# A change to a kernel

A Trainium2 kernel in raw Bass. Each change is traced through the code before it is run; then its result is given, and at the end why.

## The inputs

From the reference program:

~~~python
D_MODEL = 1024
BATCH = 1
SEQ = 256
DEPTH = 2
D_CONV_A = 512
CONV_A_WIDTH = 3
D_CONV_B = 512
CONV_B_WIDTH = 31
N_HEADS = 16
HEAD_DIM = 64
D_ATTN = N_HEADS * HEAD_DIM
BLOCK_Q = 128
N_GROUPS = 4
EXPERTS_PER_GROUP = 8
N_EXPERTS = N_GROUPS * EXPERTS_PER_GROUP
TOP_K = 2
D_EXPERT = 512
ROW_CHUNK = 256
LN_EPS = 1e-5
DEEPNORM_ALPHA = (2 * DEPTH) ** 0.25
DEEPNORM_BETA = (8 * DEPTH) ** -0.25
N_EVEN = (DEPTH + 1) // 2
N_ODD = DEPTH // 2
D_IN_EVEN = 3 * D_CONV_A + 2 * D_CONV_B
D_MIX_EVEN = D_CONV_A + D_CONV_B
RMS_EPS = 1e-6
ROPE_THETA = 500000.0
SSD_HEAD_DIM = 64
SSD_D_INNER = D_MODEL
SSD_HEADS = SSD_D_INNER // SSD_HEAD_DIM
SSD_GROUPS = 4
SSD_D_STATE = 128
SSD_CONV = 4
SSD_CHUNK = 256
SSD_CONV_DIM = SSD_D_INNER + 2 * SSD_GROUPS * SSD_D_STATE
DIL_PAIRS = ((128, 1), (512, 4), (2048, 16))
DIL_HEAD_DIM = 64
DIL_HEADS_PER_GROUP = 8
DIL_HEADS = DIL_HEADS_PER_GROUP * len(DIL_PAIRS)
DIL_QKV = DIL_HEADS * DIL_HEAD_DIM
MOBA_HEAD_DIM = 64
def setup_inputs(seed=0):
    out = dict(first_inputs(seed))
    for name, value in second_inputs(seed + 1).items():
        if name != "x":
            out[name + "_2"] = value
    return out
def setup_inputs(seed=0):
    import zlib
    import numpy as np
    out = dict(_drawn_inputs(seed))
    spreads = {}
    factors = {'even_conv_b_bias': 3.97,
     'even_norm_b_b': 7.411,
     'router_group_b': 8.0,
     'router_expert_b': 6.291,
     'even_conv_b_2': 6.188,
     'even_q_norm_2': 8.0,
     'even_k_norm_2': 8.0,
     'odd_norm_w_2': 5.751,
     'odd_q_norm_2': 8.0,
     'odd_k_norm_2': 8.0}
    for name, (base, spread) in spreads.items():
        noise = np.random.default_rng([zlib.crc32(name.encode()), seed]).standard_normal(out[name].shape)
        drawn = base * np.exp(spread * noise) if base else spread * noise
        out[name] = jnp.asarray(drawn.astype(out[name].dtype))
    for name, factor in factors.items():
        out[name] = (out[name] * factor).astype(out[name].dtype)
    return out
~~~

## The kernel

This version passes the check below. Parts that the changes do not touch are left out, as marked.

~~~python
from contextlib import ExitStack
import numpy as np
import concourse.bass as bass
from concourse import mybir
F32 = mybir.dt.float32
I32 = mybir.dt.int32
ALU = mybir.AluOpType
ACT = mybir.ActivationFunctionType
AX = mybir.AxisListType.X
P = 128
TOK = 256
D = 1024
# ... lines 13 to 16 left out
EXPERTS, GROUPS, PER_GROUP = 32, 4, 8
QUAD = 4
QUADS = EXPERTS // QUAD
SLOTS = P // QUAD
ROUNDS = TOK // SLOTS
SPINS = 4
# ... lines 23 to 25 left out
QUAD_CHUNKS = 3 * QUAD
SB_HEADS = 16
SB_PAIRS = SB_HEADS // 2
SSD_HEADS = 16
CONV_A, CONV_B = 3, 31
DIAG_TAPS = 7
VECTOR_TAPS = CONV_B - DIAG_TAPS
TAPS_BEFORE_A = 17
HEAD_COLS = 384
RING = 6
SLOT_WORDS = 4096
EXTRA = (6, 7, 8, 9)
# ... lines 38 to 43 stand in the diff
SSD_BANKS = (4, 5, 2, 3)
STICK_OUT = (6, 4)
TURNS = ["x0", "x1", "x2", "x3", "h4", "qk0", "qk1", "qk2", "h5", "qk3", "qk4"]
TURN = {name: n for n, name in enumerate(TURNS)}
def layout(items):
    at, out = 0, {}
# ... lines 50 to 53 left out
CONST, CONST_WORDS = layout([
    ("ident", P), ("alpha", P), ("upto", P), ("ones", P), ("before", P), ("from_on", P),
    ("mean", P), ("iota", SLOTS), ("rev8", 8), ("rev4", 4),
    ("stick_add", HEAD_COLS), ("ssd_add", HEAD_COLS), ("att_add", 4 * HEAD_COLS),
    ("cos", 16), ("sin", 16)])
PARAM, PARAM_WORDS = layout([
# ... lines 60 to 66 stand in the diff
    c = np.zeros((P, CONST_WORDS), np.float32)
    def put(name, value, at=0):
        a, b = CONST[name]
        value = np.asarray(value, np.float32)
# ... lines 71 to 101 left out
def build(nc, a, out, first=0, last=5):
    on = range(first, last + 1)
# ... lines 104 to 106 left out
    base, at = {}, 0
    for n in on:
        base[n] = at
# ... lines 110 to 114 left out
    with ctx:
# ... lines 116 to 118 left out
        def sem(name):
            if name not in sems:
                sems[name] = ctx.enter_context(nc.semaphore(name))
            return sems[name]
# ... lines 123 to 130 left out
        ps = ctx.enter_context(nc.psum_tensor("ps", [P, 8, 512], F32))
        def bank(b):
            return ps[:, b, :]
        def C(name):
            return con[:, CONST[name][0]:CONST[name][1]]
        def Q(name):
            return par[:, PARAM[name][0]:PARAM[name][1]]
        class Region:
            def __init__(self, at=0, whole=None, size=ARENA):
                self.at, self.whole, self.size = at, arena if whole is None else whole, size
            def __call__(self, words, pattern=None, **dims):
                v = self.whole[:, self.at:self.at + words]
                self.at += words
                assert self.at <= self.size, self.at
                return v.rearrange(pattern, **dims) if pattern else v
        ident, ones = C("ident"), C("ones")
        x = x_w[:, :].rearrange("p (t c) -> p t c", t=2)
        xT = xT_w.rearrange("p (k t) -> p k t", k=KT)
        lnr = ln_w.rearrange("p (r c) -> p r c", r=2)
# ... lines 150 to 152 left out
        slot4 = [ring[:, s * SLOT_WORDS:(s + 1) * SLOT_WORDS].rearrange("p (k n) -> p k n", k=4)
# ... lines 154 to 156 left out
        mv = sm(4, "p (t s) -> p t s", t=2)
        rstd = sm(2, "p (t s) -> p t s", t=2)
# ... lines 159 to 164 left out
        picked = sm(64, "p (t g j) -> p t g j", t=2, g=4)
# ... lines 166 to 174 left out
        wt32 = sm(64, "p (t n) -> p t n", t=2)
# ... lines 176 to 183 left out
        ln_in = sem("ln_in")
        w_in = [sem(f"w_in{s}") for s in range(RING)]
        chunk_done = sem("chunk_done")
# ... lines 187 to 190 left out
        def slot(g):
            return seq[g] % RING
        def arrive(eng, g):
            eng.wait_ge(w_in[slot(g)], 16 * (seq[g] // RING + 1))
        def wait_x(eng, stage, tiles=(0, 1)):
            for t in tiles:
                if stage == first:
                    eng.wait_ge(x_in, 32)
                else:
                    eng.wait_ge(x_ready[t], stage - first)
        def out_no(stage):
            return sum(n not in (MOE0, MOE1) for n in on if n <= stage)
        class Steps:
# ... lines 204 to 213 left out
            def run(self, ins):
                self.add(ins)
# ... lines 216 to 230 stand in the diff
        sg = r(2 * P, "p (b c) -> p b c", b=2)
        hid = r(2 * P, "p (b c) -> p b c", b=2)
# ... lines 233 to 248 stand in the diff
        ss_z = r(8 * TOK, "p (m t) -> p m t", m=8)
        ss_pad = r(2 * 4 * (TOK + 3), "p (b m t) -> p b m t", b=2, m=4)
        ss_x = r(2 * D, "p (t c) -> p t c", t=2)
        ss_cb = r(4 * HEAD_COLS, "p (g c) -> p g c", g=4)
# ... lines 253 to 261 left out
        def sq_words(n):
            at = 3072 if n == 0 and SSD in on else 4096
# ... lines 264 to 291 left out
        def layer_no(stage):
            return sum(s in on for s in (MOE0, MOE1) if s <= stage)
# ... lines 294 to 305 left out
        def _(sp):
            sp.dma_start(con[:, 0:P], a["constants"][:, 0:P]).then_inc(x_in, 16)
            sp.dma_start(x, a["x"][0].rearrange("(t p) c -> p t c", p=P)).then_inc(x_in, 16)
            def load(g, src):
                if seq[g] >= RING:
                    sp.wait_ge(chunk_done, in_ring[seq[g] - RING] + 1)
                sp.dma_start(slots[slot(g)], src).then_inc(w_in[slot(g)], 16)
            def expert_chunk(layer, quad, j):
                if j < 2 * QUAD:
                    return a["expert_up"][layer, quad * QUAD + j // 2, j % 2]
# ... lines 316 to 328 stand in the diff
                half = SLOT_WORDS // 2
                for j in range(QUAD_CHUNKS - 1):
                    load(b0 + QUAD_CHUNKS + j, expert_chunk(layer, 1, j))
                g = b0 + 2 * QUAD_CHUNKS - 1
                src = expert_chunk(layer, 1, QUAD_CHUNKS - 1)
                sp.wait_ge(chunk_done, in_ring[seq[g] - RING] + 1)
                sp.dma_start(slots[slot(g)][:, 0:half], src[:, 0:half])\
                    .then_inc(w_in[slot(g)], 16)
                sp.dma_start(slots[slot(g)][:, half:], src[:, half:])\
                    .then_inc(sem("m_tail_in"), 16)
                with sp.Fori(2, QUADS) as i:
                    for j in range(QUAD_CHUNKS):
                        b = slot(b0 + QUAD_CHUNKS + j)
                        sp.wait_ge(chunk_done, i * QUAD_CHUNKS + (b0 + j - RING + 1))
# ... lines 343 to 383 left out
        def _(pool):
            step = Steps(pool, "pool_step")
            def rotate(grp, gains):
                mul = ALU.mult
                for w in range(2):
# ... lines 389 to 396 left out
                    gain = gains[:, 64 * w:64 * w + 64].unsqueeze(1).unsqueeze(1)
# ... lines 398 to 410 left out
                    part = rope_words(grp)
# ... lines 412 to 414 left out
                    step.add(pool.tensor_tensor(x1, part[:, 0], part[:, 1], ALU.subtract))
                    step.add(pool.tensor_tensor(x2, part[:, 2], part[:, 3], ALU.add))
                    step.settle()
# ... lines 418 to 431 stand in the diff
                if stage == SSD:
# ... lines 433 to 439 left out
        def _(pe):
# ... lines 441 to 502 left out
            def conv_mixers():
# ... lines 504 to 516 left out
                pe.wait_ge(sem("cv_diag"), 4 * DIAG_TAPS)
                for m in range(4):
                    o = ps[:, 6 + m // 2, (m % 2) * TOK:(m % 2 + 1) * TOK]
                    for k in range(DIAG_TAPS):
                        at = VECTOR_TAPS + k
                        ins = pe.matmul(o, cv_diag[:, m, k, :], cv_gpad[:, m, at:at + TOK],
                                        start=(k == 0), stop=(k == DIAG_TAPS - 1))
                ins.then_inc(sem("cv_tapped"), 1)
                residual(C("alpha"))
                pe.wait_ge(sem("cv_convolved"), 1)
# ... lines 527 to 544 stand in the diff
                    for k in ks:
                        for t in range(2):
                            kk = 4 * half + k
                            ins = pe.matmul(ps[:, 6 + half, k * P:(k + 1) * P],
                                            x[:, t, kk * P:(kk + 1) * P],
                                            pick[:, t].rearrange("p e s -> p (e s)"),
# ... lines 551 to 564 stand in the diff
                        if e >= 2:
                            pe.wait_ge(s("hidden_turned"), i * QUAD + (n2 * QUAD + e - 1))
                        for half in range(2):
                            j = 2 * e + half
                            if e == 0:
                                pe.wait_ge(s("xg_high" if half else "xg_low"), i + (n1 + 1))
                            arrived(pe, i, j)
                            w = chunk_at(j)
                            for k in range(4):
                                for q in range(QUAD):
                                    ins = pe.matmul(
# ... lines 576 to 578 left out
                                        w[:, k, :].rearrange("p (g n) -> p g n", g=2)
                                        [:, :, q * P:(q + 1) * P],
# ... lines 581 to 588 stand in the diff
                        pe.transpose(ps[:, 4 + e % 2, 0:P], hid[:, e % 2, :],
                                     ident).then_inc(s("turning"), 1)
                    for e in range(QUAD):
# ... lines 592 to 594 left out
                    pe.wait_ge(s("weighted"), i + (n2 + 1))
                    pe.wait_ge(s("hidden_turned"), i * QUAD + (n2 * QUAD + QUAD - 1))
                    for t in range(2):
# ... lines 598 to 609 stand in the diff
                        w = chunk_at(2 * QUAD + k)
                        for part in (range(0, 2), range(2, 4)):
                            if part[0] and k == 3:
                                arrived(pe, i, TAIL)
                            for n in range(2):
                                for e in part:
                                    ins = pe.matmul(ps[e * SLOTS:(e + 1) * SLOTS, 6 + n, :],
                                                    hidT[:, e, k * SLOTS:(k + 1) * SLOTS],
                                                    w[:, e, n * 512:(n + 1) * 512],
# ... lines 619 to 625 stand in the diff
                    for t in range(2):
                        for n in range(2):
                            ins = pe.matmul(bank(2 * t + n), back[:, t * P:(t + 1) * P],
                                            yg[:, n * 512:(n + 1) * 512], start=False,
# ... lines 630 to 638 stand in the diff
                def router(t):
                    for k in range(KT):
                        ins = pe.matmul(ps[0:36, 6, t * P:(t + 1) * P], rw[:, layer, k, :],
# ... lines 642 to 669 left out
                pe.matmul(ps[:, 4, TOK:TOK + 32], ones, s32[:, 1, :], start=False, stop=True)\
# ... lines 671 to 680 stand in the diff
                    elif j in EXTRA:
                        if j == EXTRA[0]:
                            eng.wait_ge(sem("m_extra_in"), 16 * (len(EXTRA) - 1) * (layer + 1))
                        elif j == SPARE:
# ... lines 685 to 693 stand in the diff
                    pe.sem_inc(sem(f"m{layer}_more_chunk"), 1)
                    with pe.Fori(0, ROUNDS - 1) as rnd:
                        with pe.If(n - rnd * SLOTS > SLOTS):
                            def more(eng, i, j):
                                if j % RING == 0 and j != TAIL:
                                    eng.wait_ge(sem(f"m{layer}_more_in"),
                                                rnd * (16 * QUAD_CHUNKS * QUADS)
                                                + i * (16 * QUAD_CHUNKS) + 16 * (j + RING))
# ... lines 702 to 707 stand in the diff
                wait_T("x2")
                def quarter(c, q):
# ... lines 710 to 723 left out
                    if q == 3:
                        ins.then_inc(chunk_done, 1)
# ... lines 726 to 743 left out
                        pe.wait_ge(sem("sk_z"), pr)
# ... lines 745 to 753 left out
                    ins.then_inc(sem("sk_scored"), 1)
                def later(pr):
                    pe.wait_ge(sem("sk_sp"), pr + 1)
# ... lines 757 to 763 left out
                    pe.wait_ge(sem("sk_z"), min(pr + 2, SB_PAIRS))
# ... lines 765 to 768 left out
                def mix(pr):
                    pe.wait_ge(sem("sk_a"), pr + 1)
                    pe.wait_ge(sem("sk_taken"), 3 if pr < 4 else 6)
                    if pr:
                        pe.wait_ge(sem("sk_oT"), pr)
# ... lines 774 to 780 stand in the diff
                                          start=True, stop=False, skip_group_check=True)
# ... lines 782 to 785 left out
                    ins.then_inc(sem("sk_o"), 1)
# ... lines 787 to 797 left out
                ins.then_inc(chunk_done, 1)
# ... lines 799 to 883 left out
            def attention(grp, ahead, extra=None):
# ... lines 885 to 917 left out
                def mix(pr):
# ... lines 919 to 1091 left out
        def _(act):
# ... lines 1093 to 1113 left out
            def two_banks(b):
                return ps[:, b:b + 2, :]
            def conv_mixers():
# ... lines 1117 to 1120 left out
                for m in range(4):
                    for k in range(DIAG_TAPS):
                        at = m * CONV_B + VECTOR_TAPS + k
                        act.activation(cv_diag[:, m, k, :], ident, ACT.Copy,
                                       scale=taps[:, at:at + 1]).then_inc(sem("cv_diag"), 1)
# ... lines 1126 to 1129 left out
                act.activation(cv_a.rearrange("p (b m) t -> p b (m t)", b=2), two_banks(4),
                               ACT.Copy).then_inc(sem("cv_a_out"), 1)
# ... lines 1132 to 1135 left out
                for m in range(4):
                    act.activation(cv_mixT[:, 4 + m, :], cv_g[:, m, :], ACT.Silu,
                                   bias=Q("norm_b")[:, m:m + 1], scale=Q("norm_g")[:, m:m + 1])\
                        .then_inc(sem("cv_mixed"), 1)
                roots_table()
                root(1, 0)
                if MOE0 not in on:
                    root(1, 1)
# ... lines 1144 to 1156 stand in the diff
                                       ACT.Copy).then_inc(s("hidden_turned"), 1)
                    for e in range(QUAD):
                        act.wait_ge(chunk, i * QUAD_CHUNKS + (first_chunk + 2 * e + 2))
                        act.activation(sg[:, e % 2, :], ps[:, 4 + e % 2, 0:P],
                                       ACT.Silu).then_inc(s("silu"), 1)
                        if e:
# ... lines 1163 to 1172 stand in the diff
                    act.activation(lgT[0:36, t * P:(t + 1) * P], ps[0:36, 6, t * P:(t + 1) * P],
                                   ACT.Copy).then_inc(sem("lgT_moved"), 1)
# ... lines 1175 to 1180 left out
                act.wait_ge(sem("exp_arg"), 2 * layer_no(stage) - 1)
                act.activation(ge, ge_m, ACT.Exp).then_inc(sem("exp_out"), 1)
                act.wait_ge(sem("exp_arg"), 2 * layer_no(stage))
                act.activation(dexp[:, :, 0], gap, ACT.Exp).then_inc(sem("exp_out"), 1)
                silu_table()
                moe_round("m", layer, chunk_done, base[stage])
                act.wait_ge(sem("m_counted"), layer + 1)
# ... lines 1188 to 1196 left out
            def stick_breaking():
                g = base[STICK]
                move_T("x2", xT)
                def take(c):
                    done(g + c)
                    kind, half = c % 3, c // 3
# ... lines 1203 to 1212 left out
                def log_part(pr):
# ... lines 1214 to 1216 left out
                    act.activation(sk_l[:, pr % 2], sk_l[:, pr % 2], ACT.Ln, bias=ones[:, 0:1])\
                        .then_inc(sem("sk_l"), 1)
# ... lines 1219 to 1222 left out
                for n in range(SB_PAIRS):
                    if n == 1:
                        take(3)
# ... lines 1226 to 1232 stand in the diff
                    if n == 2:
                        take(4)
                    act.wait_ge(sem("sk_o"), n + 1)
# ... lines 1236 to 1241 left out
            def take(grp, kind, g, b=0):
                act.wait_ge(chunk_done, g + 1)
                if kind in "qk":
# ... lines 1245 to 1247 left out
                    act.wait_ge(sem("at_proj"), taken(grp) + (kind == "k") + 1)
                    if grp or kind == "k":
                        act.wait_ge(sem("head_v"), 2 * grp + (kind == "k"))
# ... lines 1251 to 1269 left out
            def attention(grp, out_g, ahead, between=lambda pr: None):
                move_T(qk_turn(grp), at_qkT, 0.125)
                def exps(pr):
# ... lines 1273 to 1276 left out
                    for hh in range(2):
                        for t in range(2):
                            h = 2 * pr + hh
                            c = slice(0, P) if t == 0 else slice(P, HEAD_COLS)
                            act.activation(at_p[:, hh, c], at_sm[:, hh, c], ACT.Exp,
                                           bias=at_nmx[:, t, h:h + 1],
# ... lines 1283 to 1420 left out
        def _(dve):
            step = Steps(dve, "dve_step")
            mul, add, sub, eq = ALU.mult, ALU.add, ALU.subtract, ALU.is_equal
            roots = [0]
            def two_banks(b):
                return ps[:, b:b + 2, :]
# ... lines 1427 to 1440 left out
            def root_parts(o, at=0):
                n = int(np.prod(o.shape[1:]))
                dims = {2: "p (a) -> p a", 3: "p (a b) -> p a b"}[len(o.shape)]
# ... lines 1444 to 1457 left out
                step.run(dve.tensor_tensor(o, y, w, mul))
# ... lines 1459 to 1465 stand in the diff
                    if stage in (MOE0, MOE1):
                        dve.wait_ge(sem("m_scattered"), 2 * QUADS * layer_no(stage) - 1 + t)
                    elif t == 0:
                        dve.wait_ge(tile_out, out_no(stage))
                    else:
                        dve.wait_ge(chunk_done, base[stage] + STAGE_CHUNKS[stage])
                def statistics(t):
                    for n in range(2):
                        step.add(dve.bn_stats(stats[:, t, n, :], bank(at[t] + n)))
                    step.settle()
# ... lines 1476 to 1492 stand in the diff
                centred(0)
                if stage in (MOE0, MOE1):
                    arrived(1)
# ... lines 1496 to 1519 left out
            def conv_mixers():
# ... lines 1521 to 1534 left out
                dve.wait_ge(chunk_done, g + 4)
                dve.wait_ge(sem("cv_a_out"), 1)
                dve.tensor_tensor(cv_apad[:, :, CONV_A - 1:],
                                  two_banks(6).rearrange("p b (m t) -> p (b m) t", m=2),
                                  cv_a, mul).then_inc(sem("cv_av"), 1)
# ... lines 1540 to 1543 left out
                dve.wait_ge(chunk_done, g + 5)
                dve.tensor_tensor(cv_mixT[:, 0:4, :],
                                  two_banks(4).rearrange("p b (m t) -> p (b m) t", m=2),
                                  cv_y, mul).then_inc(sem("cv_ya"), 1)
                dve.wait_ge(sem("cv_tapped"), 1)
# ... lines 1549 to 1559 stand in the diff
                layer_norm(CONV)
# ... lines 1561 to 1569 left out
            dims = [P, 2, QUAD, SLOTS]
            places = C("iota").unsqueeze(1).unsqueeze(1).broadcast_to(dims)
            def pick_four(four):
                rk = rankm[:, :, four].unsqueeze(3).broadcast_to(dims)
                return dve.tensor_tensor(pick, places, rk, eq)
# ... lines 1575 to 1581 stand in the diff
                    dve.wait_ge(s("gathered"), count)
                    dve.tensor_copy(xg[:, 0:4, :], ps[:, 6, :].rearrange("p (k s) -> p k s", k=4))\
                        .then_inc(s("xg_low"), 1)
# ... lines 1585 to 1596 stand in the diff
                            dve.wait_ge(s("turning"), i * QUAD + (n2 * QUAD + e - 1))
# ... lines 1598 to 1606 stand in the diff
                move_T(f"x{stage}", xT, banks=(3,))
                dve.wait_ge(sem("padded"), no)
# ... lines 1609 to 1629 left out
                four = [P, 2, 4, 8]
# ... lines 1631 to 1677 left out
            def stick_breaking():
# ... lines 1679 to 1681 left out
                def masked(pr):
                    dve.wait_ge(sem("sk_scored"), pr + 1)
                    if pr >= 2:
                        dve.wait_ge(sem("sk_d"), 2 * (pr - 1))
                    dve.tensor_tensor(sk_z[:, pr % 2], ps[:, 0:2, 0:HEAD_COLS], later_mask, add)\
                        .then_inc(sem("sk_z"), 1)
                def magnitude(pr):
                    dve.wait_ge(sem("sk_z"), pr + 1)
                    if pr >= 2:
                        dve.wait_ge(sem("sk_sp"), pr - 1)
# ... lines 1692 to 1694 left out
                def soft(pr):
                    dve.wait_ge(sem("sk_l"), pr + 1)
                    if pr >= 2:
                        dve.wait_ge(sem("sk_later"), pr - 1)
                    dve.scalar_tensor_tensor(sk_sp[:, pr % 2], sk_z[:, pr % 2], 0.0,
                                             sk_l[:, pr % 2], ALU.max, add)\
                        .then_inc(sem("sk_sp"), 1)
                def logs(pr):
# ... lines 1703 to 1709 stand in the diff
                    dve.tensor_tensor(w[:, :, TOK:], z[:, :, TOK:], ps[:, 0:2, HEAD_COLS:], sub)\
# ... lines 1711 to 1930 left out
            def block_attention():
# ... lines 1932 to 1942 left out
                def mixed(grp):
# ... lines 1944 to 1947 left out
                    dve.tensor_tensor(o, o, two_banks(4 * grp), mul).then_inc(sem("at_wT_used"), 1)
# ... lines 1949 to 1960 left out
            run = {CONV: conv_mixers, MOE0: lambda: experts(MOE0, 0), STICK: stick_breaking,
                   MOE1: lambda: experts(MOE1, 1), SSD: ssd_dilated, MOBA: block_attention}
            if first != CONV:
# ... lines 1964 to 1970 stand in the diff
    chunks = [by_partition(w_in[:, c:c + 512]) for c in columns]
    chunks += [by_partition(w_out[r:r + 512]) for r in range(0, w_out.shape[0], 512)]
    return np.ascontiguousarray(np.stack(chunks))
# ... lines 1974 to 1989 left out
def small_params(a):
# ... lines 1991 to 2012 left out
    put("a_log", row(a["even_a_log_2"][0]))
# ... lines 2014 to 2019 stand in the diff
    from concourse.bass_utils import run_bass_kernel_spmd
    nc = bacc.Bacc("TRN2", target_bir_lowering=False, num_devices=1)
    host = {k: np.asarray(v) for k, v in inputs.items()}
# ... lines 2023 to 2026 left out
    dram = {name: nc.dram_tensor(f"in_{name}", v.shape, mybir.dt.from_np(v.dtype),
                                 kind="ExternalInput").ap() for name, v in arrays.items()}
# ... lines 2029 to 2033 left out
~~~

## The check

Each version is built for the chip and then run in the instruction-level simulator with its race detector on. The run must end, and the outputs must be finite and agree with the reference within bounds. A version can fail by a data race, a semaphore race, a deadlock, NaN or inf, wrong values, a read of memory that it has not written, or a refusal by the build. The simulator fills memory that was never written with NaN and refuses most reads of bytes that still belong to an earlier tile.

## Change 1, to the kernel above

~~~diff
--- before.py
+++ after.py
@@ -38,6 +38,7 @@
 SPARE = 9
 TAIL = QUAD_CHUNKS
 ARENA = 15800
+SCRATCH = 3328
 STAGE_CHUNKS = [7, QUAD_CHUNKS * QUADS, 8, QUAD_CHUNKS * QUADS, 19, 10]
 BASE = [sum(STAGE_CHUNKS[:n]) for n in range(len(STAGE_CHUNKS))]
 CONV, MOE0, STICK, MOE1, SSD, MOBA = range(6)
@@ -60,7 +61,7 @@
     ("conv_a", 4 * CONV_A), ("conv_b", 4 * CONV_B), ("conv_bb", 4), ("norm_g", 4), ("norm_b", 4),
     ("router_w", 2 * KT * 36), ("router_b", 72), ("dt_w", KT * 16), ("conv2_w", 64),
     ("conv2_b", 16), ("norm4", 8), ("norm5", 8), ("ssd_norm", 8), ("dt_b", 16), ("a_log", 16),
-    ("d_skip", 8), ("qk4", 128), ("qk5", 128)])
+    ("d_skip", 8), ("qk4", 128), ("qk5", 128), ("ln_ffn", TOK)])
 def constants():
     r = np.arange(P)
     row, col = r[:, None], r[None, :]
@@ -216,15 +217,19 @@
                 self.settle()
         r = Region()
         cv_mixT = r(KT * TOK, "p (k t) -> p k t", k=KT)
+        cv_rstd = r(TOK)
+        cv_sq = r(4 * TOK, "p (m t) -> p m t", m=4)
+        assert r.at <= SCRATCH
+        r = Region(SCRATCH)
+        cv_gpad = r(4 * (TOK + CONV_B - 1), "p (m t) -> p m t", m=4)
         cv_sig = r(4 * TOK)
-        cv_gpad = r(4 * (TOK + CONV_B - 1), "p (m t) -> p m t", m=4)
+        cv_apad = r(4 * (TOK + CONV_A - 1), "p (m t) -> p m t", m=4)
+        r = Region(SCRATCH + SLOT_WORDS)
+        cv_diag = r(4 * DIAG_TAPS * P, "p (m k c) -> p m k c", m=4, k=DIAG_TAPS)
+        r = Region(SCRATCH + 2 * SLOT_WORDS)
+        cv_a = r(4 * TOK, "p (m t) -> p m t", m=4)
+        cv_y = r(4 * TOK, "p (m t) -> p m t", m=4)
         cv_g = r(4 * TOK, "p (m t) -> p m t", m=4)
-        cv_sq = r(4 * TOK, "p (m t) -> p m t", m=4)
-        cv_a = r(4 * TOK, "p (m t) -> p m t", m=4)
-        cv_apad = r(4 * (TOK + CONV_A - 1), "p (m t) -> p m t", m=4)
-        cv_y = r(4 * TOK, "p (m t) -> p m t", m=4)
-        cv_rstd = r(TOK)
-        cv_diag = r(4 * DIAG_TAPS * P, "p (m k c) -> p m k c", m=4, k=DIAG_TAPS)
         r = Region()
         pick = r(2 * P, "p (t e s) -> p t e s", t=2, e=QUAD)
         xg = r(KT * P, "p (k s) -> p k s", k=KT)
@@ -233,16 +238,21 @@
         lgT = hid.rearrange("p b c -> p (b c)")
         hidT = r(QUAD * P, "p (e c) -> p e c", e=QUAD)
         yg = r(D)
+        assert r.at == SCRATCH
         extra_words = [r(SLOT_WORDS) if j != SPARE else spare_w[:, :] for j in EXTRA]
         extra = [w.rearrange("p (k n) -> p k n", k=4) for w in extra_words]
         pick_w = root_w[:, 0:2 * P].rearrange("p (t e s) -> p t e s", t=2, e=QUAD)
         back = root_w[:, 2 * P:2 * P + TOK]
         r = Region()
         sk_mixT = r(KT * TOK, "p (k t) -> p k t", k=KT)
+        sk_a = [r(2 * HEAD_COLS, "p (h c) -> p h c", h=2)]
+        r = Region(SCRATCH)
         sk_qk = r(2 * KT * TOK, "p (k t) -> p k t", k=2 * KT)
         sk_v = r(2 * D, "p (t c) -> p t c", t=2)
-        sk_z, sk_l, sk_sp, sk_a = (
-            r(4 * HEAD_COLS, "p (b h c) -> p b h c", b=2, h=2) for _ in range(4))
+        sk_z = r(4 * HEAD_COLS, "p (b h c) -> p b h c", b=2, h=2)
+        r = Region(SCRATCH + 2 * SLOT_WORDS)
+        sk_l, sk_sp = (r(4 * HEAD_COLS, "p (b h c) -> p b h c", b=2, h=2) for _ in range(2))
+        sk_a.append(r(2 * HEAD_COLS, "p (h c) -> p h c", h=2))
         xa = arena[:, 0:16 * TOK].rearrange("p (m t) -> p m t", m=16)
         mixT12 = arena[:, 0:12 * TOK].rearrange("p (k t) -> p k t", k=12)
         r = Region(4096)
@@ -316,13 +326,25 @@
                 return a["expert_down"][layer, quad, j - 2 * QUAD]
             def experts(stage, layer):
                 b0 = base[stage]
-                for j in range(QUAD_CHUNKS):
+                if stage == MOE0:
+                    order = (0, 1, 2, 3, 6, 7, 8, 4, 5, 9, 10, 11)
+                else:
+                    order = (0, 1, 2, 3, 6, 4, 7, 8, 5, 9, 10, 11)
+                for j in order:
                     if j not in EXTRA:
                         load(b0 + j, expert_chunk(layer, 0, j))
                         continue
-                    if j == EXTRA[0] and stage != first:
-                        sp.wait_ge(chunk_done, b0)
-                    if j == SPARE:
+                    if j == 6 and stage == MOE0 and CONV in on:
+                        sp.wait_ge(sem("cv_ya"), 1)
+                        sp.wait_ge(sem("cv_tapped"), 1)
+                        sp.wait_ge(sem("cv_convolved"), 1)
+                    elif j == 8 and stage == MOE0 and CONV in on:
+                        sp.wait_ge(sem("cv_mixed"), 4)
+                    elif j == 6 and stage == MOE1 and STICK in on:
+                        sp.wait_ge(sem("sk_scored"), SB_PAIRS)
+                    elif j == 7 and stage == MOE1 and STICK in on:
+                        sp.wait_ge(sem("sk_o"), SB_PAIRS)
+                    elif j == SPARE:
                         sp.wait_ge(sem("logits"), layer_no(stage))
                     sp.dma_start(extra_words[j - EXTRA[0]], expert_chunk(layer, 0, j))\
                         .then_inc(sem("m_spare_in" if j == SPARE else "m_extra_in"), 16)
@@ -418,14 +440,11 @@
                     pool.sem_inc(sem("at_qk"), 1)
             pool.wait_ge(const_in, 32)
             for n, stage in enumerate(on):
-                if stage <= MOE1:
-                    kind = "ffn" if stage % 2 else "mix"
+                if stage in (CONV, STICK):
                     if n:
                         for t in range(2):
                             pool.wait_ge(x_ready[t], n)
-                    if kind == "ffn":
-                        pool.wait_ge(chunk_done, base[stage] + SPARE + 1)
-                    for k, v in enumerate((a[f"ln_{kind}_g"], a[f"ln_{kind}_b"])):
+                    for k, v in enumerate((a["ln_mix_g"], a["ln_mix_b"])):
                         pool.dma_start(lnr[:, k, :], v[stage // 2:stage // 2 + 1, :]
                                        .broadcast_to([P, D])).then_inc(ln_in, 16)
                 gains = Q("qk4") if stage == SSD else Q("qk5")
@@ -527,18 +546,18 @@
                 for m in range(4):
                     ins = pe.matmul(ps[:, 6, 0:TOK], C("mean"), cv_g[:, m, :],
                                     start=(m == 0), stop=(m == 3))
-                ins.then_inc(sem("cv_mean"), 1)
+                ins.then_inc(sem("cv_summed"), 1)
                 pe.wait_ge(sem("cv_ya"), 1)
                 output_tile(g + 5, 2, cv_mixT, C("alpha"), 0, 0, True)
                 pe.wait_ge(sem("cv_squared"), 1)
                 for m in range(4):
                     ins = pe.matmul(ps[:, 7, 0:TOK], C("mean"), cv_sq[:, m, :],
                                     start=(m == 0), stop=(m == 3))
-                ins.then_inc(sem("cv_var"), 1)
+                ins.then_inc(sem("cv_summed"), 1)
                 output_tile(g + 5, 2, cv_mixT, C("alpha"), 0, 1, True)
                 pe.wait_ge(sem("cv_mixed"), 4)
                 output(g + 5, 2, cv_mixT, C("alpha"), 1)
-            def moe_round(tag, rnd, chunk, arrived, peeled, place):
+            def moe_round(tag, rnd, chunk, arrived, peeled, place, closing=None):
                 def s(name):
                     return sem(f"{tag}_{name}")
                 def gather(half, ks=range(4)):
@@ -551,14 +570,14 @@
                                             start=(t == 0), stop=(t == 1))
                     if ks[-1] == 3:
                         ins.then_inc(s("gathered"), 1)
-                n1, n2 = rnd * (QUADS + 1), rnd * QUADS
+                n1, n2 = rnd * (QUADS if peeled else QUADS + 1), rnd * QUADS
                 pe.wait_ge(s("picked"), n1 + 1)
                 gather(0)
                 gather(1, range(0, 2) if peeled else range(4))
-                def quad(i, chunk_at):
-                    def spin(b):
-                        if not isinstance(i, int):
-                            for _ in range(SPINS):
+                def quad(i, chunk_at, opening=False, closing=None):
+                    def spin(b, n=SPINS):
+                        if not opening:
+                            for _ in range(n):
                                 pe.matmul(ps[:, b, 0:TOK], ident, x[:, 0, 0:TOK],
                                           start=True, stop=True, skip_group_check=True)
                     def up(e):
@@ -581,8 +600,9 @@
                                         start=(j % 2 == 0 and k == 0), stop=(j % 2 == 1 and k == 3),
                                         skip_group_check=True)
                             ins.then_inc(chunk, 1)
-                            spin(6)
-                            if isinstance(i, int) and j == 0:
+                            if not (closing and j == 2 * QUAD - 1):
+                                spin(6)
+                            if opening and j == 0:
                                 gather(1, range(2, 4))
                     def turn_hidden(e):
                         pe.wait_ge(s("hidden"), i * QUAD + (n2 * QUAD + e + 1))
@@ -598,12 +618,14 @@
                         ins = pe.transpose(ps[:, 4, t * P:(t + 1) * P],
                                            pick_w[:, t].rearrange("p e s -> p (e s)"), ident)
                     ins.then_inc(s("turned"), 1)
-                    pe.wait_ge(s("picked"), i + (n1 + 2))
-                    gather(0)
-                    gather(1)
+                    if not closing:
+                        pe.wait_ge(s("picked"), i + (n1 + 2))
+                        gather(0)
+                        gather(1)
                     turn_hidden(QUAD - 1)
-                    pe.wait_ge(s("xg_low"), i + (n1 + 2))
-                    pe.wait_ge(s("xg_high"), i + (n1 + 2))
+                    if not closing:
+                        pe.wait_ge(s("xg_low"), i + (n1 + 2))
+                        pe.wait_ge(s("xg_high"), i + (n1 + 2))
                     pe.wait_ge(s("hidden_turned"), i * QUAD + (n2 * QUAD + QUAD))
                     for k in range(4):
                         arrived(pe, i, 2 * QUAD + k)
@@ -619,7 +641,12 @@
                                                     start=(k == 0), stop=(k == 3),
                                                     skip_group_check=True)
                         ins.then_inc(chunk, 1)
-                        if k < 3:
+                        if closing and k == 0:
+                            pe.wait_ge(s("back_moved"), i + (n2 + 1))
+                            closing()
+                        elif closing and k == 2:
+                            spin(4, SPINS // 2)
+                        elif k < 3 and not closing:
                             spin(4)
                     pe.wait_ge(s("yg_moved"), i * 2 + (n2 * 2 + 2))
                     pe.wait_ge(s("back_moved"), i + (n2 + 1))
@@ -630,9 +657,13 @@
                                             stop=False, skip_group_check=True)
                         ins.then_inc(s("scattered"), 1)
                 if peeled:
-                    quad(0, peeled)
-                with pe.Fori(1 if peeled else 0, QUADS) as i:
-                    quad(i, place)
+                    quad(0, peeled, opening=True)
+                    with pe.Fori(1, QUADS - 1) as i:
+                        quad(i, place)
+                    quad(QUADS - 1, place, closing=closing)
+                else:
+                    with pe.Fori(0, QUADS) as i:
+                        quad(i, place)
             def experts(stage, layer):
                 no, name = layer_no(stage), f"x{stage}"
                 rw = Q("router_w").rearrange("p (l k n) -> p l k n", l=2, k=KT)
@@ -671,10 +702,11 @@
                     .then_inc(sem("totalled"), 1)
                 b0 = base[stage]
                 def arrived(eng, i, j):
+                    opening = isinstance(i, int) and i == 0
                     if j == TAIL:
-                        if not isinstance(i, int):
+                        if not opening:
                             eng.wait_ge(sem("m_tail_in"), i * 16 + 16 * (QUADS - 1) * layer)
-                    elif not isinstance(i, int):
+                    elif not opening:
                         g = b0 + QUAD_CHUNKS + j
                         eng.wait_ge(w_in[slot(g)], i * (16 * QUAD_CHUNKS // RING)
                                     + 16 * (seq[g] // RING + 1 - QUAD_CHUNKS // RING))
@@ -685,9 +717,18 @@
                             eng.wait_ge(sem("m_spare_in"), 16 * (layer + 1))
                     else:
                         arrive(eng, b0 + j)
+                def norm_rows(which):
+                    for j in range(4):
+                        r = 8 * layer + 4 * which + j
+                        ins = pe.matmul(ps[:, 4 + 2 * which + j // 2,
+                                           (j % 2) * TOK:(j % 2 + 1) * TOK],
+                                        ident[0:16, r:r + 1].broadcast_to([16, P]),
+                                        Q("ln_ffn")[0:16, :], start=True, stop=True)
+                    return ins
                 moe_round("m", layer, chunk_done, arrived,
                           lambda j: extra[j - EXTRA[0]] if j in EXTRA else slot4[slot(b0 + j)],
-                          lambda j: slot4[slot(b0 + QUAD_CHUNKS + j)])
+                          lambda j: slot4[slot(b0 + QUAD_CHUNKS + j)],
+                          lambda: norm_rows(0).then_inc(sem("ln_rows"), 1))
                 pe.wait_ge(sem("m_counted"), layer + 1)
                 n = pe.value_load(cnt_i[0:1, :], min_val=0, max_val=TOK)
                 with pe.If(n > SLOTS):
@@ -702,6 +743,7 @@
                             moe_round(f"m{layer}_more", rnd, sem(f"m{layer}_more_chunk"), more,
                                       None, lambda j: slot4[j % RING])
                     pe.sem_inc(sem(f"m{layer}_more_over"), 1)
+                norm_rows(1).then_inc(sem("ln_rows"), 1)
             def stick_breaking():
                 g = base[STICK]
                 transposes("x2", x, normed(STICK))
@@ -774,7 +816,7 @@
                     c = (pr % 2) * TOK
                     for first_tile in (True, False):
                         for hh in range(2):
-                            h, w = 2 * pr + hh, sk_a[:, pr % 2, hh, :]
+                            h, w = 2 * pr + hh, sk_a[pr % 2][:, hh, :]
                             o = ps[64 * hh:64 * hh + 64, 3, c:c + TOK]
                             if first_tile:
                                 pe.matmul(o, sk_v[:, 0, h * 64:(h + 1) * 64], w[:, 0:TOK],
@@ -1144,13 +1186,14 @@
             def moe_round(tag, rnd, chunk, first_chunk):
                 def s(name):
                     return sem(f"{tag}_{name}")
-                n1, n2 = rnd * (QUADS + 1), rnd * QUADS
+                main = tag == "m"
+                n1, n2 = rnd * (QUADS if main else QUADS + 1), rnd * QUADS
                 def move_xg(count):
                     act.wait_ge(s("gathered"), count)
                     act.activation(xg[:, 4:8, :], ps[:, 7, :].rearrange("p (k s) -> p k s", k=4),
                                    ACT.Copy).then_inc(s("xg_high"), 1)
                 move_xg(n1 * 2 + 2)
-                with act.Fori(0, QUADS) as i:
+                def quad(i, closing=False):
                     def move_hidden(e):
                         act.wait_ge(s("turning"), i * QUAD + (n2 * QUAD + e + 1))
                         act.activation(hidT[:, e, :], ps[:, 4 + e % 2, 0:P],
@@ -1163,10 +1206,19 @@
                             move_hidden(e - 1)
                     act.wait_ge(s("turned"), i + (n2 + 1))
                     act.activation(back, ps[:, 4, 0:TOK], ACT.Copy).then_inc(s("back_moved"), 1)
-                    move_xg(i * 2 + (n1 * 2 + 4))
+                    if not closing:
+                        move_xg(i * 2 + (n1 * 2 + 4))
                     move_hidden(QUAD - 1)
+                    if closing:
+                        act.wait_ge(sem("ln_rows"), 2 * rnd + 1)
+                        act.activation(lnr[:, 0, :].rearrange("p (n c) -> p n c", n=2),
+                                       two_banks(4), ACT.Copy).then_inc(sem("ln_gain_moved"), 1)
                     act.wait_ge(chunk, i * QUAD_CHUNKS + (first_chunk + QUAD_CHUNKS))
                     act.activation(yg[:, 0:512], bank(6), ACT.Copy).then_inc(s("yg_moved"), 1)
+                with act.Fori(0, QUADS - 1 if main else QUADS) as i:
+                    quad(i)
+                if main:
+                    quad(QUADS - 1, closing=True)
             def experts(stage, layer):
                 def move_lgT(t):
                     act.wait_ge(sem("routed"), 2 * (layer_no(stage) - 1) + t + 1)
@@ -1226,7 +1278,7 @@
                     if n == 4:
                         take(5)
                     act.wait_ge(sem("sk_arg"), n + 1)
-                    act.activation(sk_a[:, n % 2], sk_a[:, n % 2], ACT.Exp)\
+                    act.activation(sk_a[n % 2], sk_a[n % 2], ACT.Exp)\
                         .then_inc(sem("sk_a"), 1)
                     if n + 1 < SB_PAIRS:
                         log_part(n + 1)
@@ -1459,7 +1511,7 @@
             def inv_root(o, i, scale, eps):
                 root_end(o, root_begin(o, i, scale, eps))
             def layer_norm(stage):
-                rows = 32 * (stage - first + 1)
+                mixer = stage in (CONV, STICK)
                 begun = {}
                 at = STICK_OUT if stage == STICK else (0, 2)
                 def arrived(t):
@@ -1476,17 +1528,23 @@
                     step.run(dve.bn_aggr(mv[:, t, :], stats[:, t].rearrange("p n s -> p (n s)")))
                     begun[t] = root_begin(rstd[:, t], mv[:, t, 1:2], 1.0, LN_EPS, t)
                 def centred(t):
-                    dve.wait_ge(ln_in, rows)
+                    if mixer:
+                        dve.wait_ge(ln_in, 32 * sum(n in (CONV, STICK) for n in on if n <= stage))
+                    else:
+                        dve.wait_ge(sem("ln_gain_moved"), layer_no(stage))
+                    gain = lnr[:, 0, :].rearrange("p (n c) -> p n c", n=2)
                     step.add(dve.scalar_tensor_tensor(
                         x[:, t].rearrange("p (n c) -> p n c", n=2), two_banks(at[t]),
-                        mv[:, t, 0:1], lnr[:, 0, :].rearrange("p (n c) -> p n c", n=2),
-                        sub, mul))
+                        mv[:, t, 0:1], gain, sub, mul))
                 def scaled(t):
                     root_end(rstd[:, t], begun[t], t)
+                    if not mixer:
+                        dve.wait_ge(sem("ln_rows"), 2 * layer_no(stage))
                     for n in range(2):
                         part = x[:, t, n * 512:(n + 1) * 512]
-                        ins = dve.scalar_tensor_tensor(part, part, rstd[:, t, 0:1],
-                                                       lnr[:, 1, n * 512:(n + 1) * 512], mul, add)
+                        bias = lnr[:, 1, n * 512:(n + 1) * 512] if mixer else bank(6 + n)
+                        ins = dve.scalar_tensor_tensor(part, part, rstd[:, t, 0:1], bias, mul,
+                                                       add)
                         ins.then_inc(x_ready[t] if n else sem("x_half"), 1)
                 arrived(0)
                 statistics(0)
@@ -1549,11 +1607,11 @@
                 dve.tensor_tensor(cv_g, two_banks(6).rearrange("p b (m t) -> p (b m) t", m=2),
                                   cv_g, add).then_inc(sem("cv_convolved"), 1)
                 dve.wait_ge(sem("cv_convolved"), 1)
-                dve.wait_ge(sem("cv_mean"), 1)
+                dve.wait_ge(sem("cv_summed"), 1)
                 step.run(dve.tensor_tensor(
                     cv_g, cv_g, ps[:, 6:7, 0:TOK].broadcast_to([P, 4, TOK]), sub))
                 dve.tensor_tensor(cv_sq, cv_g, cv_g, mul).then_inc(sem("cv_squared"), 1)
-                dve.wait_ge(sem("cv_var"), 1)
+                dve.wait_ge(sem("cv_summed"), 2)
                 inv_root(cv_rstd, ps[:, 7, 0:TOK], 1.0, LN_EPS)
                 dve.tensor_tensor(cv_g, cv_g, cv_rstd.unsqueeze(1).broadcast_to([P, 4, TOK]), mul)\
                     .then_inc(sem("cv_normed"), 1)
@@ -1575,7 +1633,8 @@
             def moe_round(tag, rnd, chunk, first_chunk, choose_first=True):
                 def s(name):
                     return sem(f"{tag}_{name}")
-                n1, n2 = rnd * (QUADS + 1), rnd * QUADS
+                main = tag == "m"
+                n1, n2 = rnd * (QUADS if main else QUADS + 1), rnd * QUADS
                 def choose(four):
                     pick_four(four).then_inc(s("picked"), 1)
                 def move_xg(count):
@@ -1585,12 +1644,14 @@
                 if choose_first:
                     choose(slice(0, QUAD))
                 move_xg(n1 * 2 + 1)
-                with dve.Fori(0, QUADS) as i:
+                def quad(i, closing=False):
                     dve.wait_ge(s("gathered"), i * 2 + (n1 * 2 + 2))
-                    wt = wt32[:, :, bass.ds(i * QUAD, QUAD)].unsqueeze(3).broadcast_to(dims)
+                    four = slice(i * QUAD, i * QUAD + QUAD) if closing else bass.ds(i * QUAD, QUAD)
+                    wt = wt32[:, :, four].unsqueeze(3).broadcast_to(dims)
                     dve.tensor_tensor(pick_w, pick, wt, mul).then_inc(s("weighted"), 1)
-                    dve.wait_ge(s("weighted"), i + (n2 + 1))
-                    choose(bass.ds(i * QUAD + QUAD, QUAD))
+                    if not closing:
+                        dve.wait_ge(s("weighted"), i + (n2 + 1))
+                        choose(bass.ds(i * QUAD + QUAD, QUAD))
                     for e in range(QUAD):
                         dve.wait_ge(s("silu"), i * QUAD + (n2 * QUAD + e + 1))
                         if e >= 2:
@@ -1598,9 +1659,14 @@
                         dve.tensor_tensor(hid[:, e % 2, :], sg[:, e % 2, :],
                                           ps[:, 4 + e % 2, P:TOK], mul)\
                             .then_inc(s("hidden"), 1)
-                    move_xg(i * 2 + (n1 * 2 + 3))
+                    if not closing:
+                        move_xg(i * 2 + (n1 * 2 + 3))
                     dve.wait_ge(chunk, i * QUAD_CHUNKS + (first_chunk + QUAD_CHUNKS))
                     dve.tensor_copy(yg[:, 512:], bank(7)).then_inc(s("yg_moved"), 1)
+                with dve.Fori(0, QUADS - 1 if main else QUADS) as i:
+                    quad(i)
+                if main:
+                    quad(QUADS - 1, closing=True)
             def experts(stage, layer):
                 no = layer_no(stage)
                 dve.memset(rankm[:, :, 32:], 0.0).then_inc(sem("padded"), 1)
@@ -1703,7 +1769,7 @@
                     dve.wait_ge(sem("sk_later"), pr + 1)
                     if pr >= 2:
                         dve.wait_ge(sem("sk_o"), pr - 1)
-                    w, z = sk_a[:, pr % 2], sk_z[:, pr % 2]
+                    w, z = sk_a[pr % 2], sk_z[:, pr % 2]
                     dve.tensor_tensor(w[:, :, 0:TOK], z[:, :, 0:TOK],
                                       ps[:, 2, :].rearrange("p (h c) -> p h c", h=2), sub)\
                         .then_inc(sem("sk_d"), 1)
@@ -1964,7 +2030,7 @@
                 wait_x(dve, first)
             for stage in on:
                 run[stage]()
-INPUTS = ["x", "ln_mix_g", "ln_mix_b", "ln_ffn_g", "ln_ffn_b"]
+INPUTS = ["x", "ln_mix_g", "ln_mix_b"]
 def by_partition(w):
     return w.reshape(-1, P, w.shape[1]).transpose(1, 0, 2).reshape(P, -1)
 def stream(w_in, columns, w_out):
@@ -2014,6 +2080,8 @@
     put("d_skip", column(np.repeat(a["even_d_skip_2"][0], 64)))
     put("qk4", row(np.concatenate([a["even_q_norm_2"][0], a["even_k_norm_2"][0]])))
     put("qk5", row(np.concatenate([a["odd_q_norm_2"][0], a["odd_k_norm_2"][0]])))
+    rows = np.stack([a["ln_ffn_g"], a["ln_ffn_b"]], 1).reshape(16, TOK)
+    p[0:16, PARAM["ln_ffn"][0]:PARAM["ln_ffn"][1]] = rows
     return p
 def kernel(**inputs):
     import concourse.bacc as bacc
~~~

### Trace

1. Hunks in order.
 - `SCRATCH = 3328` is added. PARAM gains `("ln_ffn", TOK)`.
 - The arena views of conv, experts and stick move. `sk_a` becomes a list of two.
 - SP loads expert chunks in a new `order`, with waits on `cv_ya`, `cv_tapped`, `cv_convolved`, `cv_mixed`, `sk_scored` and `sk_o`.
 - Pool loads `lnr` only for CONV and STICK.
 - `cv_mean` and `cv_var` merge into `cv_summed`.
 - PE `moe_round` gains `closing`, `opening`, and a peeled last quad for tag "m". `norm_rows` writes banks 4, 5 and later 6, 7, with `ln_rows`.
 - ACT and DVE peel the last quad. ACT moves banks 4 and 5 into `lnr[:, 0, :]` and increments `ln_gain_moved`.
 - DVE `layer_norm` takes its bias from `bank(6 + n)` for expert stages.
 - The host drops the `ln_ffn_*` arrays and packs `rows` into `p`.

2. Do the conv views fit their slots? The low part is 2048 + 256 + 1024 = 3328, which equals SCRATCH. Slot 0 holds 4·286 = 1144, plus 1024, plus 4·258 = 1032, so 3200. Slot 1 is 4·7·128 = 3584. Slot 2 is 3·1024 = 3072. Each is below 4096. The expert part is 256 + 1024 + 256 + 256 + 512 + 1024 = 3328, so `assert r.at == SCRATCH` holds, and 3328 + 3·4096 = 15616 is below ARENA.

3. Does SP overwrite conv data that is still read? Chunk 6 covers `cv_gpad`, `cv_sig` and `cv_apad`. The diagonal taps end at `cv_tapped`, the final add at `cv_convolved`, and the first-path product at `cv_ya`. Chunk 7 covers `cv_diag`, also ended by `cv_tapped`. Chunk 8 covers `cv_g`, last read by the four Silu activations, which is `cv_mixed` 4. The vector-tap lines are left out; their result is what `cv_g, add` sums. On the printed lines these waits suffice.

4. The same for stick. `sk_qk` is 16·256 = 4096, exactly slot 0, and `sk_scored` ≥ 8 ends its scoring. Slot 1 holds 2048 + 1536 = 3584 (`sk_v`, `sk_z`). Slot 2 holds 1536·2 + 768 = 3840. Both are loaded after `sk_o` ≥ 8, which follows `sk_a`, `sk_arg`, and so the last reads of `sk_z`, `sk_sp` and `sk_a[1]`. `sk_a[0]` ends at 2816, below SCRATCH.

5. Can the new load order deadlock? MOE0's ring sequence is still 0 to 5, 10, 11. Chunk 3 has seq 10 and waits for conv chunk 4. The conv waits then need only conv chunks, all issued earlier. In MOE1, chunk 4 waits for stick chunk 6, issued long before. `m_extra_in` still receives three increments a layer against the wait for 48·(layer + 1). No cycle appears.

6. `cv_summed`: both increments are on PE matmuls, and MATMULs complete in program order, so waits at 1 and 2 each have one meaning. DVE at 1 reads bank 6, and at 2 bank 7.

7. Peeled counts for tag "m": `picked` gets 1 + 7 = 8 a layer and `n1 = 8·rnd`. `gathered` gets 2 + 14 = 16. DVE in quad 7 waits for 7·2 + n1·2 + 2 = 16 + 2·n1, which is met. ACT's last `move_xg`, at i = 6, waits for 12 + 4 = 16. The "more" rounds keep `QUADS + 1`. With i = 7 an int, `opening` is False, so TAIL still waits for 112 + 112·layer and other chunks wait on `w_in` with 7·32 plus the offset. Closed.

8. Are the norm rows the right values? `rows` stacks g and b per layer into 16 rows of 256, so layer 1 gain is rows 8 to 11 and bias 12 to 15; `r = 8 * layer + 4 * which + j` agrees. The stationary operand has 16 partitions and 128 repeats of one-hot column r, so each output partition gets row r. Output is 256 fp32 inside one bank. The load of `par` is in lines left out.

9. Are banks 4 and 5 free when `closing()` starts? PE has waited for `hidden_turned` for all four experts and for `back_moved`. The `hidden` waits cover the DVE reads of columns P to TOK. So no earlier reader remains at k = 0.

10. Do banks 4 and 5 stay untouched until ACT has moved them? Trace quad 7 with `closing` set.
 - k = 0: `pe.wait_ge(s("back_moved"), i + (n2 + 1))`, then `closing()`. That issues four matmuls: bank 4 columns 0:256 and 256:512, then bank 5 likewise. The last increments `ln_rows`.
 - k = 1: the first branch needs k == 0, the second k == 2, the third `not closing`. Only the down matmuls into banks 6 and 7 run.
 - k = 2: the down matmuls, then `spin(4, SPINS // 2)`, which is two trips. The peeled call leaves `opening` False, so `if not opening` lets them run. Each is `pe.matmul(ps[:, b, 0:TOK], ident, x[:, 0, 0:TOK], start=True, ...)` with b = 4, overwriting columns 0 to 255 of bank 4, the first quarter of the gain row.
 - ACT: `act.wait_ge(sem("ln_rows"), 2 * rnd + 1)` then a copy of `two_banks(4)`, which reads bank 4 columns 0 to 511, and `ln_gain_moved`.

11. Does any wait put that ACT read before the spin? `ln_gain_moved` is waited on only by DVE in `centred`. Between `closing()` and the spin, PE waits only in `arrived(pe, 7, 9)` and `arrived(pe, 7, 10)`, plus possibly TAIL, which comes at k = 3. Those wait on `w_in`, filled by SP's DMAs, which wait on `chunk_done`, incremented by PE itself. None derives from ACT's copy. PE's next wait on ACT is `yg_moved`, after the k loop and so after the spin. Nothing else orders the pair.

12. Would the ordinary spin be excused by the same reasoning? In quads 0 to 6, `spin(4)` follows the wait for `hidden_turned` of the last expert, and ACT issues its `back` copy before that `move_hidden`. ScalarE's queue is strict FIFO, and the final copies out of banks 4 and 5 are thereby behind PE. The closing quad differs: a fresh read of bank 4 is added after that wait, and the spin is kept. The Trainium skill's PSUM page says TensorE writing and ScalarE reading one bank and quadrant together is a collision that hardware does not arbitrate, and asks for a semaphore by bank. Here there is none.

13. Remaining places. `norm_rows(1)` writes banks 6 and 7 after PE waited for `yg_moved` 2, so the `yg` copies are over. The waits for `ln_rows` at 2·layer_no stand before DVE reads them. Pool's STICK load into `lnr` waits for `x_ready` 2, after MOE0's reads of the gain. The VectorE bias operand is one PSUM input beside SBUF ones, which is allowed. PARAM grows by 1 KiB a partition; the full SBUF total cannot be formed, since allocation lines are left out.

14. Weighing: one unordered pair exists on every schedule, PE's `spin(4, SPINS // 2)` against ACT's copy of `two_banks(4)` in the closing quad of MOE0. Timing may let ACT finish during k = 1, so values could come out right, but the race detector needs an ordering and finds none. The forecast is a data race on PSUM bank 4. A build refusal from unseen SBUF totals is the less likely rival.

Verdict before the run: it fails with a data race (chance of passing: 5 in 100).

### Result

The version failed with a data race.

~~~text
PsumBankConflict: PSUM bank conflict (core 0): PE WRITE(ps) and the earlier Activation READ(ps) both use PSUM bank 4, partitions 0-31, and nothing orders them: the earlier instruction is Activation instruction #137 and engine PE is only synchronized with Activation instructions through #136.
Prior Instruction I-5558 : ACT Activation wait:S[ln_rows]>=1 out=[dt.float32@spare_set+2048:[[4096, 128], [1, 1024]]] in=[dt.float32@ps_set+2048:[[4096, 128], [1, 1024]], 0, 1, 0] func=ActivationFunctionType.Copy  update:S[ln_gain_moved]++1
Current Instruction I-2059 :  PE Matmult out=[dt.float32@ps_set+2048:[[4096, 128], [1, 256]]] in=[dt.float32@x_tok_set:[[2048, 128], [1, 256]], dt.float32@constants_sb_set:[[3276, 128], [1, 128]]] start_tensor_calc=True stop_tensor_calc=True tile_size=(128, 128) tile_position=(0, 0) 
~~~

## Trying a fix

Steps 10 and 11 found it: I-5558 is ACT's `two_banks(4)` copy, Activation #137, and I-2059 is PE's `spin(4, SPINS // 2)` into bank 4. PE knows Activation only through #136, so it needs a wait on `ln_gain_moved` before that spin.

~~~diff
--- before.py
+++ after.py
@@ -646,4 +646,5 @@
                             closing()
                         elif closing and k == 2:
+                            pe.wait_ge(sem("ln_gain_moved"), rnd + 1)
                             spin(4, SPINS // 2)
                         elif k < 3 and not closing:
~~~

The wait counts one ACT copy per layer, so `rnd + 1` covers #137 and its successor in MOE1. ACT's copy needs only `ln_rows`, issued at k = 0, so no cycle forms. Later writes to banks 4 and 5 follow `yg_moved`. The main risk is a fault hidden so far: DVE still reads banks 6 and 7 for tile 1 while left-out transposes may begin on tile 0, or an SBUF total. Chance of passing: 80 in 100.

The patched version passed the check.

The run confirms that one wait on `ln_gain_moved` closes the fault and that no second one shows in this check; the patched version was not run on a chip. It cures the fault and keeps the spin and the early gain rows. It gives up the overlap of ACT's copy with PE's work from the k = 2 spin on. The forecast's risk of early transposes into banks 6 and 7 was a guess at left-out lines; the check found no such conflict. The printed code shows no other place to mend.

## Why change 1 failed

The rule is the message's, and the Trainium skill's PSUM page states it for hardware: two engines' accesses to one bank and quadrant need a semaphore between them. Before the change ACT read nothing new from banks 4 and 5 after the last `hidden_turned`, so PE's wait for it covered every `spin(4)` of that quad. A chip would be harmed whenever the two overlap; a spin landing before the copy would also put wrong values in the gain.

The trace in hindsight. Right outcome, right cause: steps 10 and 11 decided it, and both hold.

Three details slip. In step 1 the expert views do not move: the diff only adds `assert r.at == SCRATCH` behind them. In step 12 quad 0 of the main round issues no spin, since `opening` is True there. In step 13 the `yg_moved` wait of quad 7 is for 16·(layer + 1), not 2. None of the three changes a conclusion of the trace.

Recounted: 2048 + 256 + 1024 = 3328; slot sums 3200, 3584, 3072; `sk_a[0]` ends at 2816; `gathered` 16 a layer; 256 words written in bank 4. All agree.

Steps 3 and 8 rested partly on left-out lines (the vector taps and the load of `par`), as did step 13's open SBUF total. The failing build reached the simulator, and the patched version differs by one wait, so its pass settles those for this check, along with the deadlock question of step 5. The trace named no second fault, and none appeared.

To carry over. When a change puts a new PSUM result into a bank that filler matmuls also write, check that some wait on PE orders the next filler after the read of that result. The reader's own completion semaphore serves, as does a wait on anything ordered after that completion; a semaphore that only the final consumer awaits does not order PE.
